# A change to a kernel

A Trainium2 kernel in raw Bass. Each change is traced through the code before it is run; then its result is given, and at the end why.

## The inputs

From the reference program:

~~~python
D_MODEL = 1024
BATCH = 1
SEQ = 256
DEPTH = 2
GRID_W = 64
CTX_LEN = 256
ROPE_BASE = 10000.0
EPS = 1e-6
N_MOD = 6
N_EVEN = (DEPTH + 1) // 2
N_ODD = DEPTH // 2
ATTN_BLK = 128
CONV_W = 4
CONV_PAD = (2, 1)
MLA_HEADS = 8
MLA_NOPE = 64
MLA_ROPE = 32
MLA_QK = MLA_NOPE + MLA_ROPE
MLA_V = 64
MLA_Q_RANK = 384
MLA_KV_RANK = 256
LRU_WIDTH = 512
LRU_BLOCKS = 8
LRU_BLOCK_DIM = LRU_WIDTH // LRU_BLOCKS
LRU_C = 8.0
AB_IN = MLA_Q_RANK + MLA_KV_RANK + MLA_ROPE + 2 * LRU_WIDTH
AB_OUT = MLA_HEADS * MLA_V + LRU_WIDTH
SWA_HEADS = 8
SWA_KV_HEADS = 2
SWA_HD = 64
WINDOW = 128
SSD_HEADS = 8
SSD_HD = 64
SSD_INNER = SSD_HEADS * SSD_HD
SSD_STATE = 128
SSD_GROUPS = 2
SSD_CHUNK = 128
SSD_CONV_DIM = SSD_INNER + 2 * SSD_GROUPS * SSD_STATE
CD_IN = SWA_HEADS * SWA_HD + 2 * SWA_KV_HEADS * SWA_HD + SSD_INNER + SSD_CONV_DIM + 2 * SSD_HEADS
CD_OUT = SWA_HEADS * SWA_HD + SSD_INNER
N_EXPERTS = 32
N_GROUPS = 4
EXPERTS_PER_GROUP = N_EXPERTS // N_GROUPS
TOP_K = 2
~~~

The reference program's inputs, by name, type and shape:

~~~text
x: float32 [1, 256, 1024]
c: float32 [1, 1024]
ctx: float32 [1, 256, 1024]
c_ctx: float32 [1024]
ada_w: float32 [2, 1024, 6144]
ada_b: float32 [2, 6144]
norm1_g: float32 [2, 1024]
norm2_g: float32 [2, 1024]
ab_w_in: float32 [1, 1024, 1696]
ab_w_out: float32 [1, 1024, 1024]
mla_q_norm_g: float32 [1, 384]
mla_w_q_up: float32 [1, 384, 768]
mla_kv_norm_g: float32 [1, 256]
mla_w_kv_up: float32 [1, 256, 1024]
mla_q_head_g: float32 [1, 96]
mla_k_head_g: float32 [1, 96]
lru_conv_w: float32 [1, 4, 512]
lru_conv_b: float32 [1, 512]
lru_w_a: float32 [1, 2, 8, 64, 64]
lru_b_a: float32 [1, 2, 512]
lru_w_x: float32 [1, 2, 8, 64, 64]
lru_b_x: float32 [1, 2, 512]
lru_lambda: float32 [1, 2, 512]
cd_w_in: float32 [1, 1024, 2320]
cd_w_out: float32 [1, 1024, 1024]
swa_q_head_g: float32 [1, 64]
swa_k_head_g: float32 [1, 64]
swa_sink: float32 [1, 8]
ssd_conv_w: float32 [1, 4, 1024]
ssd_conv_b: float32 [1, 1024]
ssd_a_log: float32 [1, 2, 8]
ssd_dt_bias: float32 [1, 2, 8]
ssd_d: float32 [1, 2, 8]
ssd_norm_g: float32 [1, 512]
router_w: float32 [1024, 32]
router_b: float32 [32]
moe_w_gate: float32 [2, 32, 1024, 512]
moe_w_up: float32 [2, 32, 1024, 512]
moe_w_down: float32 [2, 32, 512, 1024]
~~~

## The kernel

This version passes the check below. Parts that the changes do not touch are left out, as marked.

~~~python
import numpy as np
from contextlib import ExitStack
import concourse.bass as bass
from concourse import mybir
F32 = mybir.dt.float32
I32 = mybir.dt.int32
U32 = mybir.dt.uint32
ALU = mybir.AluOpType
ACT = mybir.ActivationFunctionType
AX = mybir.AxisListType
P = 128
D = 1024
# ... lines 13 to 15 left out
LT = SEQ // P
# ... lines 17 to 98 left out
class Modulation:
# ... lines 100 to 144 left out
    def load_tables(self, engine, done):
        i, Q = self.c.i, self.Q
        for q in range(Q):
# ... lines 148 to 152 left out
            for pair in range(len(self.scales) // 2):
                layer, ch = self.chunks[self.scales[2 * pair]]
                src = i[f"norm{ch // 6 + 1}_g"][layer].rearrange("(ch q n) -> q ch n", q=Q, n=P)[q]
                engine.dma_start(self.rows_of(self.gain, q, 2 * pair, 2 * pair + 2), src.partition_broadcast(2)).then_inc(done, 16)
# ... lines 157 to 422 left out
def project_lru_stage(c, m, w_in, md, ada_in):
    nc, i = c.nc, c.i
    S = c.sem
# ... lines 426 to 441 left out
        S(x) for x in ("log_a_ready", "tanh_ready", "a_ready", "root_in_ready", "root_ready", "lru_gate_gelu"))
# ... lines 443 to 635 left out
def mla_stage(c, m, md, ada_in, used, next_chunks):
    nc, i = c.nc, c.i
    S = c.sem
    lat_mean, lat_root, lat_norm, lat_turned, cq_t, ckv_t = (
        S(x) for x in ("latent_mean", "latent_root", "latent_normed", "latent_turned", "cq_turned_copied", "ckv_turned_copied"))
    up_squared, gains_set = S("up_squared"), S("gain_columns_set")
    up, up_out, mean_r, root_r, head_ready, head_turned, head_copied = (
        S(x) for x in ("up_product", "up_copied", "head_mean", "head_root", "head_ready", "head_turned", "head_t_copied"))
# ... lines 644 to 845 left out
def attention_stage(c, units, q_of, k_of, v_of, scale, dst_t, p, pt, sink=None, mask=None, sp_work=None, sp_end=None, md=None, out=None, store_rows=None, ada_in=None, freed=None, norm=None):
# ... lines 847 to 868 left out
    with nc.Block() as block:
# ... lines 870 to 902 left out
        def _(pe):
# ... lines 904 to 928 left out
            for j in range(pairs):
# ... lines 930 to 942 left out
                for part, a in enumerate(ada_after.get(j, ())):
# ... lines 944 to 989 left out
        def _(dve):
# ... lines 991 to 1020 left out
            for u in range(n):
# ... lines 1022 to 1032 left out
                if u % 2:
# ... lines 1034 to 1042 left out
                    for part, a in enumerate(ada_after.get(j, ())):
# ... lines 1044 to 1049 left out
YB = 4
# ... lines 1051 to 1054 left out
        self.after, self.left = after, left
# ... lines 1056 to 1075 left out
class MoE:
    def __init__(self, c, layer):
# ... lines 1078 to 1093 left out
        self.before = cut(c.scr, 320, 2, P)
# ... lines 1095 to 1101 left out
        self.which = c.scr[:, o + 192:o + 224].bitcast(U32).rearrange("p (t e) -> p t e", e=8)
# ... lines 1103 to 1111 left out
        self.prior, self.spare = c.scr[:, 1960:1992], c.scr[:, 1992:2024]
# ... lines 1113 to 1137 left out
        self.yb = [c.scr[j * MB:(j + 1) * MB, 1216:1216 + D] for j in range(YB)]
# ... lines 1139 to 1142 left out
        self.pair = cut(c.scr, 4096, NT, 2, D)
        self.last_rows = c.scr[:, 1216:1216 + D]
        self.scatter = [c.scr[:, at:at + P] for at in (0, P, 320, 320 + P)]
        self.rel, self.early, self.slot_f = cut(c.scr, 2832, YB, TOPK * NT), c.scr[:, 2864:2872], c.scr[:, 2872:2880]
        self.hit_all, self.spread_t = cut(c.ht_flat, 2 * D, TOPK * NT, YB, MB), cut(c.ht_flat, 3 * D, NT, P)
        self.gate = [c.ht[:, 0:4, s * LT * P:(s + 1) * LT * P] for s in range(2)]
def output_front_stage(c, m, tiles, ahead, out, sp_work):
    nc, nt = c.nc, m.nt
    S = c.sem
    product, taken = S("out_product"), S("out_added")
    means, roots, scaled, turned, ht_ready, ht_odd, h_ready = (
        S(x) for x in ("square_means", "roots_ready", "rows_scaled", "x_turned", "ht_ready", "ht_odd", "h_ready"))
    part_logits, part_copied, logits, scored, chosen, ranked, stacked = (
        S(x) for x in ("part_logits", "part_copied", "router_logits", "router_scores", "experts_chosen", "ranks", "ident_stacked"))
# ... lines 1157 to 1175 left out
    with nc.Block() as block:
# ... lines 1177 to 1329 left out
        def _(dve):
# ... lines 1331 to 1441 left out
            go(v.tensor_scalar(c.bound[0:1, NE + 1:NE + 2], places[0:1, 1, NE - 1:NE], -1.0 - YB, None, ALU.add))
# ... lines 1443 to 1513 left out
def experts_stage(c, m, used=()):
    nc, nt = c.nc, m.nt
    S = c.sem
    gathered, xt_ready, gu_first, gu_product, silu_r, hm_ready, hmt_ready, y_product, y_copied = (
        S(x) for x in ("rows_gathered", "rows_turned", "gate_up_first_half", "gate_up_product", "silu_ready", "hidden_ready", "hidden_turned",
                       "down_product", "block_out_copied"))
    rest_stored = S("last_blocks_stored")
    y_stored = [S(f"block_out_stored{j}") for j in range(YB)]
    hits, picked, moved_on = S("slot_hits"), S("rows_picked"), S("slots_moved_on")
    released, slots_known = S("slot_part_free"), S("slots_known")
    slots_cut, spread_made, spread_turned, weighed = S("late_slots_cut"), S("late_spread_made"), S("late_spread_turned"), S("first_rows_weighed")
# ... lines 1525 to 1534 left out
    def all_stored_but_one(engine):
        return bound(engine, NE + 1, NE - 1 - YB, last_block - 1 - YB)
    with nc.Block() as block:
        @block.sync
        def _(sp):
# ... lines 1540 to 1583 left out
            for j in range(1, YB):
# ... lines 1585 to 1589 left out
        def _(pool):
# ... lines 1591 to 1593 left out
            pool.wait_ge(rows_stored, YB)
            pool.wait_ge(slot_free, 1)
            for t in range(nt):
                for k in range(TOPK):
                    pool.indirect_dma_start(m.pair[:, t, k, :], None, c.sorted_out,
# ... lines 1599 to 1658 left out
        def _(act):
# ... lines 1660 to 1675 left out
                act.wait_ge(y_copied, b + 2)
                act.dma_start(c.sorted_out[bass.ds(b * MB, MB), :], m.yb[j]).then_inc(stored, 16)
            def weigh(t):
                act.wait_ge(rows_in[t], 32)
                nc.scalar.activation(m.pair[:, t, 0, :], m.pair[:, t, 0, :], ACT.Copy, scale=c.wsel[:, t:t + 1]).then_inc(weighed, 1)
            for j in range(YB):
                act.sem_inc(y_stored[j], 16)
            with act.Fori(0, quads) as r:
                for j in range(YB):
                    block_out(r * YB + j, j, y_stored[j], r * 16 + 16)
                act.sem_inc(rest_stored, 16 * YB)
            act.sem_inc(rest_stored, 16)
            act.wait_ge(y_stored[0], quads * 16 + 16)
            with act.Fori(quads * YB, but_one + 1) as b:
                block_out(b, 0, rest_stored, b * 16 + 16)
            for j in range(YB):
                b = but_one + (j + 1)
                gate(b)
                if j == YB - 1:
                    weigh(2)
                    weigh(3)
                if j == 0:
                    copy_out(b, j, rest_stored, b * 16 + 16)
                else:
                    copy_out(b, j, y_stored[j], quads * 16 + 16)
                if j == YB - 2:
                    weigh(0)
                    weigh(1)
        @block.vector
        def _(dve):
            v = nc.vector
            def begin_picks():
                dve.sem_inc(gathered, 1)
                dve.sem_inc(hits, 1)
                dve.sem_inc(picked, 1)
                v.tensor_scalar(m.cur, m.cur, float(-MB), None, ALU.add).then_inc(moved_on, 1)
                dve.wait_ge(moved_on, 1)
            def pick(n):
                v.tensor_tensor(m.hit, m.count.unsqueeze(1).unsqueeze(1).to_broadcast([P, 2, nt, MB]),
                                m.cur.unsqueeze(3).to_broadcast([P, 2, nt, MB]), ALU.is_equal).then_inc(hits, 1)
                dve.wait_ge(hits, n + 1)
                v.tensor_tensor(m.pick, m.hit[:, 0], m.hit[:, 1], ALU.add).then_inc(picked, 1)
                v.tensor_scalar(m.cur, m.cur, float(-MB), None, ALU.add).then_inc(moved_on, 1)
                dve.wait_ge(moved_on, n + 1)
            def turn_rows():
                turn_gathered(c, m).then_inc(xt_ready, 1)
            dve.sem_inc(xt_ready, 1)
            slots_of_rows(c, m)
            dve.sem_inc(slots_known, 1)
            def hidden(b):
                dve.wait_ge(silu_r, b + 1)
                v.tensor_tensor(m.hm, m.sg, c.ps[1][:, FQ:2 * FQ], ALU.mult).then_inc(hm_ready, 1)
                dve.wait_ge(hm_ready, b + 1)
                v.transpose(m.hmt, m.hm.rearrange("p (j k) -> p k j", k=DE // P)).then_inc(hmt_ready, 1)
                dve.wait_ge(gathered, b + 2)
                turn_rows()
                pick(b + 2)
            def spread_late_rows():
                step, go, wait = c.dve_chain.step, c.dve_chain.go, c.dve_chain.wait
                cur, C = m.cur.rearrange("p k t -> p (k t)"), TOPK * NT
                for g in range(YB):
                    go(v.tensor_scalar(m.rel[:, g, :], cur, float((2 - g) * MB), None, ALU.add))
                go(v.tensor_scalar(m.early, cur, -2.0 * MB, None, ALU.is_lt))
                go(v.tensor_copy(m.slot_f, c.slot[:]))
                wait()
                step(v.tensor_tensor(m.hit_all, m.count.unsqueeze(1).unsqueeze(1).to_broadcast([P, C, YB, MB]),
                                     m.rel.rearrange("p g c -> p c g").unsqueeze(3).to_broadcast([P, C, YB, MB]), ALU.is_equal))
                by_slot = m.hit_all.rearrange("p c g j -> p c (g j)")
                step(v.tensor_tensor(by_slot, by_slot, c.wsel[:].unsqueeze(2).to_broadcast([P, C, P]), ALU.mult))
                v.tensor_tensor(m.spread_t, by_slot[:, 0:NT, :], by_slot[:, NT:C, :], ALU.add).then_inc(spread_made, 1)
                go(v.tensor_tensor(c.wsel[:], c.wsel[:], m.early, ALU.mult))
                step(v.tensor_tensor(m.slot_f, m.slot_f, m.early, ALU.mult))
                step(v.tensor_copy(c.slot[:], m.slot_f))
                dve.sem_inc(slots_cut, 1)
            begin_picks()
            pick(1)
            but_one = all_stored_but_one(dve)
            with dve.Fori(0, but_one + 1) as b:
                hidden(b)
            spread_late_rows()
# ... lines 1756 to 1764 stand in the diff
def add_early_rows(c, m, t):
    step, v = c.dve_chain.step, c.nc.vector
    y0, y1 = m.pair[:, t, 0, :], m.pair[:, t, 1, :]
    y0_k = y0.rearrange("p (k n) -> p k n", n=LT * P)
    step(v.scalar_tensor_tensor(y0, y1, c.wsel[:, NT + t:NT + t + 1], y0, ALU.mult, ALU.add))
    step(v.tensor_tensor(y0_k, y0_k, m.gate[t // LT], ALU.mult))
    step(v.tensor_tensor(c.x[:, t, :], c.x[:, t, :], y0, ALU.add))
def experts_sum_stage(c, m, out):
    nc, nt = c.nc, m.nt
    S = c.sem
    gathered, xt_ready, gu_first, gu_product, silu_r, hm_ready, hmt_ready, y_product = (
        S(x) for x in ("rows_gathered", "rows_turned", "gate_up_first_half", "gate_up_product", "silu_ready", "hidden_ready", "hidden_turned", "down_product"))
    hits, picked, moved_on, released = S("slot_hits"), S("rows_picked"), S("slots_moved_on"), S("slot_part_free")
    slots_known, weights_wide, cleared = S("slots_known"), S("weights_wide_copied"), S("block_sums_cleared")
    matched, spread_ready, col_moved, gated = S("slots_matched"), S("weights_spread"), S("slot_col_moved"), S("block_out_gated")
    half_added, added = S("half_block_added"), S("block_added")
    copied, stored = [S(f"sums_copied{t}") for t in range(nt)], S("out_stored")
    last_block = MAXB[m.layer]
    FQ, DQ = DE // CB, D // CB
    ROUNDS = NE // RING
    def bound(engine, e, low, high):
        at = slice(e, e + 1) if isinstance(e, int) else bass.ds(e, 1)
        return engine.value_load(c.bound[0:1, at], min_val=low, max_val=high)
    def total(engine):
        return bound(engine, NE, NE, last_block)
    with nc.Block() as block:
        @block.sync
        def _(sp):
            spare = range(RING, RING + len(m.spare_down))
            def refill(place, j):
                end = bound(sp, place - (RING - 1), 1, last_block)
                e = place if isinstance(place, int) and place in spare else bound(sp, place + (NE + 2), 0, NE - 1)
                if isinstance(place, int) and place == RING:
                    for half in range(2):
                        sp.wait_ge((gu_first, gu_product)[half], end)
                        sp.sem_inc(released, 1)
                        load_gate_up_half(c, m, sp, e, j, half, m.gu_in[j])
                    return
                sp.wait_ge(gu_product, end)
                sp.sem_inc(released, 1)
                if isinstance(place, int) and place == NE - 1:
                    for half in range(2):
                        load_gate_up_half(c, m, sp, e, j, half, m.last_gu_in[half])
                else:
                    load_gate_up(c, m, sp, e, j)
            def refill_down(place, before, j):
                end = bound(sp, before + 1, 1, last_block)
                e = bound(sp, place + (NE + 2), 0, NE - 1)
                sp.wait_ge(y_product, end)
                sp.sem_inc(released, 1)
                if isinstance(place, int) and place == NE - 1:
                    for half in range(2):
                        load_half(c, m, sp, e, j, "moe_w_down", half, m.last_down_in[half])
                else:
                    load_matrix(c, m, sp, e, j, "moe_w_down")
            for place in range(RING, 2 * RING):
                refill(place, place - RING)
                refill_down(place + RING if place in spare else place, place - RING, place - RING)
            for place in range(2 * RING, 3 * RING):
                refill(place, place - 2 * RING)
                if place - RING not in spare:
                    refill_down(place, place - RING, place - 2 * RING)
            with sp.Fori(3, ROUNDS) as r:
                for j in range(RING):
                    refill(r * RING + j, j)
                    refill_down(r * RING + j, (r - 1) * RING + j, j)
            for place in range(ROUNDS * RING, NE):
                refill(place, place % RING)
                refill_down(place, place - RING, place % RING)
            for t in range(nt):
                sp.wait_ge(copied[t], 2)
                sp.dma_start(out[0, t * P:(t + 1) * P, :], c.x[:, t, :]).then_inc(stored, 16)
            sp.wait_ge(stored, 16 * nt)
        @block.tensor
        def _(pe):
            def gather():
                gather_rows(c, m, m.pick, range(nt)).then_inc(gathered, 1)
            def spread_slots():
                pe.wait_ge(slots_known, 1)
                for k in range(TOPK):
# ... lines 1845 to 2028 left out
def combine_project_ssd_stage(c, mo, m, prefetch, w_in, load_wo, used):
    nc, i = c.nc, c.i
    S = c.sem
# ... lines 2032 to 2040 left out
        S(x) for x in ("mod_columns_in", "eps_set", "square_means", "roots_ready", "rows_scaled", "x_turned", "ht_even", "ht_odd"))
# ... lines 2042 to 2047 left out
        S(x) for x in ("xs_turned", "xs_copied", "cumulated", "cb_product", "cb_masked", "row_broadcast", "exponent_ready", "decay_ready",
                       "mixer_ready", "pair_done", "y_done"))
    y_mean, y_root, y_sq, consts = S("y_mean"), S("y_root"), S("y_squares"), S("ones_set")
    kb_ready, to_end_ready, xdt_end, b_turned, b_copied, state_product, state_out, c_ready = (
        S(x) for x in ("kb_ready", "decay_to_end", "inputs_to_end", "b_turned", "b_copied", "state_product", "state_copied", "c_scaled"))
# ... lines 2053 to 2055 left out
        S(x) for x in ("head_mean", "head_root", "head_ready", "head_turned", "head_t_copied", "queries_copied"))
# ... lines 2057 to 2087 left out
    with nc.Block() as block:
        @block.sync
        def _(sp):
            row = (mo.layer + 1) * NMOD * D
# ... lines 2092 to 2123 left out
        def _(pe):
# ... lines 2125 to 2224 left out
            for t in LATE_ORDER:
                for half in range(2):
                    nc.tensor.matmul(c.ps[LATE_BANKS[t][half]][:], mo.scatter[t], mo.last_rows[:, half * BANK:(half + 1) * BANK],
# ... lines 2228 to 2299 left out
                h, d = head_of(n)
                e, row = m.e[n % 6], c.ps[1 + n % 4][:, 0:SEQ]
                off = slice(P, SEQ) if d == 0 else slice(0, P)
                act.wait_ge(e_in, 2 * n + 2)
                nc.scalar.activation(e[:, d, off], row[:, off], ACT.Exp, bias=m.kb[:, d, column(n):column(n) + 1])
                nc.scalar.activation(e[:, LT, :], row, ACT.Exp)
                nc.scalar.activation(m.diagonal[n % 6], m.diagonal[n % 6], ACT.Exp).then_inc(e_exp, 1)
            def square(t):
                act.wait_ge(added, t + 1)
                nc.scalar.activation(c.h[:, t, :], c.x[:, t, :], ACT.Square, scale=D ** -0.5, accum_out=sum_sq[:, t:t + 1]).then_inc(means, 1)
            def root(s):
                act.wait_ge(means, (s + 1) * LT)
                of_stream = sum_sq[:, s * LT:(s + 1) * LT]
                nc.scalar.activation(of_stream, of_stream, ACT.Sqrt, bias=norm_eps).then_inc(roots, 1)
            def evict(s):
                for b in (0, 2):
                    act.wait_ge(turned, 4 * s + b + 1)
                    for k in (2 * b, 2 * b + 1):
                        last = nc.scalar.activation(c.ht[:, k, s * W:(s + 1) * W], c.bank(4 + b, 2, W)[:, k % 2, :], ACT.Identity,
                                                    bias=modcol[:, s, 0, k:k + 1], scale=modcol[:, s, 1, k:k + 1])
                    last.then_inc(act_evicted, 1)
            act.wait_ge(eps_set, 1)
            nc.scalar.activation(c.stat[:, NT + 1:NT + 2], norm_eps, ACT.Sqrt)
            square(0)
            square(1)
            root(0)
            act.wait_ge(cols_in, 16 * len(streams))
            evict(0)
            square(2)
            square(3)
            root(1)
            evict(1)
            act.wait_ge(steps_in, 32)
            nc.scalar.activation(m.alog, m.alog, ACT.Exp).then_inc(a_exp, 1)
            act.wait_ge(dt_e, 1)
            nc.scalar.activation(m.sp[0], m.sp[0], ACT.Exp).then_inc(dt_exp, 1)
            for t in range(LT):
                act.wait_ge(product, done(QUERY + t))
                nc.scalar.activation(m.q[:, t, :], c.ps[bank_of(QUERY + t)][:], ACT.Copy).then_inc(q_out, 1)
            for j in range(8):
                n = wide(j)
                act.wait_ge(product, XBC + j + 1)
                nc.scalar.activation(m.xbp[:, j, 0:n, 2:2 + SEQ], c.bank(bank_of(XBC + j), 2, SEQ)[:, 0:n], ACT.Copy).then_inc(out_a, 1)
                act.wait_ge(conv_r, j + 1)
                nc.scalar.activation(m.u[:, j, 0:n * SEQ], m.u[:, j, 0:n * SEQ], ACT.Silu).then_inc(u_ready, 1)
                if j == 1:
                    act.wait_ge(mean_r, 1)
                    nc.scalar.activation(ss, ss, ACT.Sqrt).then_inc(root_r, 1)
                if j in (5, 6):
                    copy_input(2 * (j - 5))
                    copy_input(2 * (j - 5) + 1)
            act.wait_ge(kb_ready, 1)
            nc.scalar.activation(m.to_end, m.kb[:, LT:, :], ACT.Exp).then_inc(to_end_ready, 1)
            def copy_heads(b):
                act.wait_ge(head_turned, b + 1)
                src = c.bank(5, 4, P)
                if b < 2:
                    dst = m.kt[:, :, 2 * b * P:(2 * b + 2) * P].rearrange("p h (t n) -> p t h n", t=2)
                    src = src.rearrange("p (t h) n -> p t h n", t=2)
                else:
                    dst = m.qt[:, :, (b - 2) * P:(b - 1) * P]
                nc.scalar.activation(dst, src, ACT.Copy).then_inc(head_copied, 1)
            copy_heads(0)
            act.wait_ge(b_turned, 1)
            nc.scalar.activation(m.b_t, c.bank(2, 2, LT, P), ACT.Copy).then_inc(b_copied, 1)
            for j in range(4):
                act.wait_ge(product, GATE + j + 1)
                nc.scalar.activation(m.z[:, j, :], c.ps[bank_of(GATE + j)][:, 0:SEQ], ACT.Silu).then_inc(out_a, 1)
                if j < 2:
                    copy_heads(j + 1)
            copy_heads(3)
            for n in range(NS):
                decay(n)
            for j in range(4):
                act.wait_ge(y_done, j + 1)
                nc.scalar.activation(m.sq[:, j, :], m.y[:, j, :], ACT.Square).then_inc(y_sq, 1)
            act.wait_ge(y_mean, 1)
            nc.scalar.activation(m.root, c.ps[5][:, 0:SEQ], ACT.Sqrt, bias=m.eps, scale=1.0 / SI).then_inc(y_root, 1)
        @block.vector
        def _(dve):
# ... lines 2380 to 2386 stand in the diff
                dve.wait_ge(scattered, n)
                return v.tensor_tensor(rows, c.bank(LATE_BANKS[t][half], 2, LT * P), mo.gate[t // LT][:, 2 * half:2 * half + 2, :], ALU.mult)
            def add(t):
                for half in range(2):
                    cols = slice(half * BANK, (half + 1) * BANK)
                    step(take(t, half))
                    last = v.tensor_tensor(c.x[:, t, cols], c.x[:, t, cols], late(t)[:, cols], ALU.add)
                last.then_inc(added, 1)
            def scale(s):
                of_stream = sum_sq[:, s * LT:(s + 1) * LT]
                dve.wait_ge(roots, s + 1)
                step(v.reciprocal(of_stream, of_stream))
                for t in range(s * LT, (s + 1) * LT):
                    v.tensor_scalar(c.h[:, t, :], c.x[:, t, :], sum_sq[:, t:t + 1], None, ALU.mult).then_inc(scaled, 1)
            def evict(s):
                for b in (1, 3):
                    dve.wait_ge(turned, 4 * s + b + 1)
                    for k in (2 * b, 2 * b + 1):
                        last = v.tensor_scalar(c.ht[:, k, s * W:(s + 1) * W], c.bank(4 + b, 2, W)[:, k % 2, :],
                                               modcol[:, s, 1, k:k + 1], modcol[:, s, 0, k:k + 1], ALU.mult, ALU.add)
                    last.then_inc(dve_evicted, 1)
            v.memset(norm_eps, EPS).then_inc(eps_set, 1)
            add(0)
            add(1)
            go(take(3, 0))
            step(take(3, 1))
            dve.sem_inc(tile_taken, 1)
# ... lines 2414 to 2419 stand in the diff
            scale(1)
            evict(1)
            for u in range(NT):
                dve.wait_ge(product, done(u))
                v.tensor_copy(m.dt[:, u, :], c.ps[bank_of(u)][:, KV:KV + 2 * SH]).then_inc(out_v, 1)
                v.tensor_copy(m.kv[:, u, :], c.ps[bank_of(u)][:, 0:KV]).then_inc(out_v, 1)
            dve.wait_ge(out_v, 2 * NT)
            dve.wait_ge(steps_in, 32)
            step(v.tensor_tensor(m.dt[:, :, :], m.dt[:, :, :], m.bias.unsqueeze(1).to_broadcast([P, NT, 2 * SH]), ALU.add))
            softplus_head(c, m.dt[:, :, :], m.sp[0])
            dve.sem_inc(dt_e, 1)
            dve.wait_ge(dt_exp, 1)
            softplus_tail(c, m.dt[:, :, :], *m.sp)
            dve.wait_ge(a_exp, 1)
            step(v.tensor_scalar(m.alog, m.alog, -1.0, None, ALU.mult))
            step(v.tensor_tensor(m.a[:, :, :], m.dt[:, :, :], m.alog.unsqueeze(1).to_broadcast([P, NT, 2 * SH]), ALU.mult))
            dve.sem_inc(a_ready, 1)
            dve.wait_ge(side, SMALL)
            step(v.tensor_tensor(m.d2[:, 0, :], m.d2[:, 0, :], m.d2[:, 1, :], ALU.add))
            pairs = m.d2[:, 0, :].rearrange("p (j half) -> p half j", half=2)
            go(v.tensor_copy(m.d_col[0:HD, :], pairs[0:HD, 0, :]))
            go(v.tensor_copy(m.d_col[HD:P, :], pairs[HD:P, 1, :]))
            dve.wait_ge(pads, 1)
            k_rows = m.kv[:, :, 0:KVH * HD].rearrange("p t (h f) -> p t h f", h=KVH)
            q_rows = m.q.rearrange("p t (h f) -> p (t h) f", h=NH)
            def square_keys():
                sq = m.work[:, 0:NT * KVH * HD]
                step(v.tensor_tensor(sq.rearrange("p (t h f) -> p t h f", t=NT, h=KVH), k_rows, k_rows, ALU.mult))
                step(v.tensor_reduce(ss_k, sq.rearrange("p (n f) -> p n f", f=HD), AX.X, ALU.add))
            def square_queries():
                dve.wait_ge(q_out, LT)
                sq = m.work.rearrange("p (n f) -> p n f", f=HD)
                step(v.tensor_tensor(sq, q_rows, q_rows, ALU.mult))
                step(v.tensor_reduce(ss_q, sq, AX.X, ALU.add))
                v.tensor_scalar(ss, ss, 1.0 / HD, EPS, ALU.mult, ALU.add).then_inc(mean_r, 1)
            def turn_pairs(rows, t, heads):
                t1, t2 = (m.work[:, j * 256:j * 256 + heads * 32].rearrange("p (h a f) -> p h a f", h=heads, a=2) for j in range(2))
                rope(c, rows, m.rope[:, 0, t], m.rope[:, 1, t], t1, t2, heads, HD // 4)
            def norm_keys():
                dve.wait_ge(root_r, 1)
                step(v.reciprocal(ss, ss))
                by_row = ss_k.rearrange("p (t h) -> p t h", t=NT).unsqueeze(3).to_broadcast([P, NT, KVH, HD])
                step(v.tensor_tensor(k_rows, k_rows, by_row, ALU.mult))
                for t in range(NT):
                    step(v.tensor_tensor(k_rows[:, t], k_rows[:, t], m.kg.unsqueeze(1).to_broadcast([P, KVH, HD]), ALU.mult))
                for t in range(LT):
                    turn_pairs(k_rows[:, t], t, KVH)
                dve.sem_inc(head_ready, 1)
            def scale_queries():
                step(v.tensor_tensor(q_rows, q_rows, ss_q.unsqueeze(2).to_broadcast([P, LT * NH, HD]), ALU.mult))
                step(v.tensor_tensor(q_rows, q_rows, m.qg.unsqueeze(1).to_broadcast([P, LT * NH, HD]), ALU.mult))
            def turn_queries(t):
                turn_pairs(q_rows[:, t * NH:(t + 1) * NH], t, NH)
                dve.sem_inc(head_ready, 1)
            def starts():
                dve.wait_ge(cum_r, 1)
                acc = c.ps[0][:, 0:NT * 2 * SH].rearrange("p (t h) -> p t h", t=NT)
                step(v.tensor_scalar(m.kb[:, 0:LT, :], acc[:, 0:LT, :], -1.0, None, ALU.mult))
                step(v.tensor_tensor(m.kb[:, LT:, :], acc[:, LT:, :], m.a[:, LT:, :], ALU.subtract))
                dve.sem_inc(kb_ready, 1)
            between = (square_queries, None, norm_keys, scale_queries, lambda: turn_queries(0), lambda: turn_queries(1), starts, None)
            square_keys()
            for j in range(8):
                dve.wait_ge(out_a, j + 1)
                conv_channels(c, m.u, m.xbp, j, [c.cols_cd[:, 8 * w + j:8 * w + j + 1] for w in range(4)], c.cols_cd[:, 32 + j:33 + j], 4, wide(j))
                dve.sem_inc(conv_r, 1)
                if between[j]:
                    between[j]()
            def mask_grams(g):
                dve.wait_ge(gram, g + 1)
                for d in range(2):
                    go(v.tensor_tensor(m.cb[:, d, g, 0:LT, :], c.bank(1 + 2 * g, 2, SEQ), m.tri[:, 2 * d:2 * d + 2, :], ALU.mult))
                c.dve_chain.wait()
                dve.sem_inc(gram_out, 1)
            mask_grams(0)
            dve.wait_ge(xs_copied, NT)
            dve.wait_ge(to_end_ready, 1)
            step(v.tensor_tensor(m.dt_end, m.dt[:, LT:, :], m.to_end, ALU.mult))
            def weigh_inputs(s, steps):
                for d in range(2):
# ... lines 2500 to 2543 left out
def program(nc, ins, outs):
    with ExitStack() as ctx:
# ... lines 2546 to 2553 left out
        mo = MoE(c, 0)
# ... lines 2555 to 2564 left out
        used = c.done_semaphores([*mo.semaphores, *late_in])
# ... lines 2566 to 2570 left out
        after = {NH // 2 * (u // 2 + 1) + 2 + u % 2: (u, range(KC)) for u in range(2 * (NT - 1))}
        out = Output(c, 0, everyone, after, [(u, range(KC)) for u in range(2 * (NT - 1), 2 * NT)], m.wo, (m.attn_t, m.gr), 9120, (1344, 3072), wo_in)
        units = [(h, t, 0 if t < LT else LT) for t in everyone for h in range(NH)]
        attention_stage(c, units, lambda h, t: m.qt[0:QK, h, t * P:(t + 1) * P], lambda h: m.kt[0:QK, h, :],
                        lambda h, k: m.v[:, k, h * VD:(h + 1) * VD], QK ** -0.5, m.attn_t, m.p, m.pt, sp_work=loads, sp_end=lambda sp: load_expert(c, mo, sp, 0, 0), md=last, out=out, store_rows=store_rows, ada_in=last_in,
                        norm=(mo, [(0, 2), (1, 4)], lambda t: c.h[:, t, :], len(units) - 3))
        def first_weights(sp):
            load_matrix(c, mo, sp, 2, 2, "moe_w_down")
            load_matrix(c, mo, sp, 1, 1, "moe_w_down")
        used = c.done_semaphores([*mo.semaphores, wo_in, out.gate_in])
        output_front_stage(c, mo, everyone, 2, out, first_weights)
        experts_stage(c, mo, used)
# ... lines 2583 to 2586 left out
        done_moe, mo = mo, MoE(c, 1)
# ... lines 2588 to 2591 left out
        combine_project_ssd_stage(c, done_moe, m, first_chunks, w_in, load_wo, c.done_semaphores([*w_in, wo_in, *mo.semaphores]))
        def loads(sp):
            load_expert(c, mo, sp, 0, 0)
            load_matrix(c, mo, sp, 1, 1, "moe_w_down")
            load_matrix(c, mo, sp, 2, 2, "moe_w_gate")
            load_spare_down(c, mo, sp, RING + 1)
        attn_half, scan_half = range(4), range(4, KC)
        after = {0: (2, scan_half), 1: (3, scan_half), 2: (0, scan_half), 3: (1, scan_half), 5: (0, attn_half), 6: (1, attn_half)}
# ... lines 2600 to 2603 left out
        attention_stage(c, units, lambda h, t: m.qt[half_of(h), h // 2, t * P:(t + 1) * P], lambda h: m.kt[half_of(h), h // (NH // KVH), :],
                        lambda h, k: m.kv[:, k, KVH * HD + h // (NH // KVH) * HD:KVH * HD + (h // (NH // KVH) + 1) * HD],
                        HD ** -0.5, m.attn_t, m.p, m.pt, sink=m.sink, mask=lambda t: (1 - t, m.far[:, t, :]), sp_work=loads, out=out,
                        freed=(4, lambda sp: load_matrix(c, mo, sp, 1, 1, "moe_w_up")),
                        norm=(mo, [(0, 6)], lambda t: c.ht_flat[:, 3072:3072 + D], len(units) - 1))
        def first_weights(sp):
            load_matrix(c, mo, sp, 2, 2, "moe_w_up")
        output_front_stage(c, mo, range(LT), 1, out, first_weights)
        experts_sum_stage(c, mo, outs["out"])
# ... lines 2613 to 2648 left out
~~~

## The check

Each version is built for the chip and then run in the instruction-level simulator with its race detector on. The run must end, and the outputs must be finite and agree with the reference within bounds. A version can fail by a data race, a semaphore race, a deadlock, NaN or inf, wrong values, a read of memory that it has not written, or a refusal by the build. The simulator fills memory that was never written with NaN and refuses most reads of bytes that still belong to an earlier tile.

## Change 1, to the kernel above

~~~diff
--- before.py
+++ after.py
@@ -1756,9 +1756,10 @@
             dve.wait_ge(m.gate_in, 16 * (nt // LT))
             for j in range(YB):
                 hidden(but_one + (j + 1))
-                for t in {YB - 2: (0, 1), YB - 1: (2,)}.get(j, ()):
-                    dve.wait_ge(weighed, t + 1)
-                    add_early_rows(c, m, t)
+                if j == YB - 2:
+                    for t in range(LT):
+                        dve.wait_ge(weighed, t + 1)
+                        add_early_rows(c, m, t)
             dve.wait_ge(spread_turned, 1)
             for t in range(nt):
                 v.tensor_copy(m.scatter[t], c.bank(4, nt, P)[:, t, :])
@@ -2380,7 +2381,7 @@
             step, go, v = c.dve_chain.step, c.dve_chain.go, nc.vector
             KV = 2 * KVH * HD
             def late(t):
-                return mo.pair[:, min(t, 2), int(t == 3), :]
+                return c.h[:, t, :]
             def take(t, half):
                 n = 2 * LATE_ORDER.index(t) + half + 1
                 rows = late(t)[:, half * BANK:(half + 1) * BANK].rearrange("p (k n) -> p k n", n=LT * P)
@@ -2414,6 +2415,7 @@
             scale(0)
             dve.wait_ge(cols_in, 16 * len(streams))
             evict(0)
+            add_early_rows(c, mo, 2)
             add(2)
             add_early_rows(c, mo, 3)
             v.tensor_tensor(c.x[:, 3, :], c.x[:, 3, :], late(3), ALU.add).then_inc(added, 1)
~~~

### Trace

1. The diff, hunk by hunk.
 - `experts_stage`, vector: the table `{YB - 2: (0, 1), YB - 1: (2,)}` becomes `if j == YB - 2` with `range(LT)`. It touches `weighed`, `m.pair`, `c.x` and the DVE chain.
 - `late(t)`: the target moves from `mo.pair[:, min(t, 2), int(t == 3), :]` to `c.h[:, t, :]`.
 - `combine_project_ssd_stage`, vector: `add_early_rows(c, mo, 2)` is inserted between `evict(0)` and `add(2)`. It touches `pair[:, 2]`, `c.wsel[:, NT + 2]`, `gate[1]` and `c.x[:, 2]`.

2. The experts loop. YB = 4 and LT = 256/128 = 2, so at j = 2 the DVE waits `weighed` >= 1 and then >= 2, and handles tiles 0 and 1 as before. ACT issues `weigh(0)` and `weigh(1)` at its j = 2, after `copy_out`. At j = 3 ACT runs `gate(b)`, `weigh(2)`, `weigh(3)`, `copy_out`. `weighed` still ends at 4, and no remaining wait asks for more than 2. There is no hang here.

3. What did the removed wait `weighed` >= 3 also order? After the loop the DVE writes `m.scatter[t]` at `c.scr` columns 0, 128, 320 and 448. ACT work up to `gate` at j = 3 is still ordered by `dve.wait_ge(silu_r, b + 1)` in `hidden`. Only `weigh(2)` itself and its `rows_in[2]` wait drop out. `weigh(2)` touches `pair[:, 2, 0]` and `c.wsel[:, 2]`. `pair` starts at column 4096, clear of scatter, and `wsel` is not written after `spread_late_rows`. Nothing later in that block needed the wait.

4. Are the tile 2 inputs complete when combine reads them? ACT executes `act.wait_ge(rows_in[t], 32)`, which covers both k rows, and then scales slot 0, all inside the experts block. Combine is a later `nc.Block()`. Tile 3 reaches `add_early_rows(c, mo, 3)` by exactly this route: `weighed` = 4 has no DVE wait. Tile 2 precedes it on ACT, so the block boundary that orders tile 3 orders tile 2 too.

5. Does something destroy `pair[:, 2]` before the new call? `cut(c.scr, 4096, NT, 2, D)` puts tile 2 at 8192 to 10240. In the old `late`, tiles 0 and 1 used `pair[0, 0]` and `pair[1, 0]`, tile 2 used `pair[2, 0]`, and tile 3 used `pair[2, 1]`. The old tile 3 rows sat in 9216 to 10240 from `take(3, ...)` until the last add. Left unchanged, the old `take(3)` would overwrite y1 before `add_early_rows(2)`; the second hunk moves that write to `c.h[:, 3]`. Any loads gated on `tile_taken` or `added` already had to avoid 8192 to 10240 until this point. The loads themselves are left out.

6. The gate. `gate[1]` is `c.ht[:, 0:4, 256:512]`. `evict(0)` writes columns 0 to W; `add(2)`, already after it, reads `gate[1]` in `take`, so stream 0 eviction leaves it intact. `evict(1)` on either engine needs `turned` for stream 1, after `scale(1)`, after `root(1)`, after `square(2)` and `square(3)`, hence after `added` = 4. The new read is closed by that chain.

7. `c.h` against ACT. `add(0)`: `take(0, half)` writes `c.h[:, 0]`, the add reads it, and the second half's add increments `added` to 1. `square(0)` waits `added` >= 1 and then overwrites `c.h[:, 0]` with its squares. Tile 1 is the same at 2. `scale(0)` writes `c.h[:, 0]` and `[:, 1]` only after `roots` >= 1.

8. Does `c.h[:, 3]` survive? It is written by `take(3, 0)` and `take(3, 1)`, with a chain wait, and read at the final add. Between these, `scale(0)` touches tiles 0 and 1; `square(2)` touches tile 2, after `added` = 3; `square(3)` waits for 4, which the final add produces. Stream 0 turning is fed by `scaled` tiles 0 and 1. No printed writer reaches tile 3 early.

9. Shape and legality: `c.h[:, t, :]` is D wide, like `c.x[:, t, :]`. A half of 512 rearranges to 2 x 256, matching the PSUM and gate operands. `take` has one PSUM input and one SBUF input, within the limit of one PSUM tensor input in the Trainium skill's PSUM page.

10. DVE neighbours. The Trainium skill's VectorE page warns that same-engine read-after-write is unsafe without a semaphore. All three instructions in `add_early_rows` use `step`, so `c.x[:, 2]` has settled before `add(2)` reads it; its takes are stepped too. Each of the early and late contributions enters `c.x[:, 2]` once, in the old order.

11. Forecast: the riskiest new access is the early write of `c.h[:, 3]`, closed by `act.wait_ge(added, t + 1)` in `square`. The moved `pair[:, 2]` read is closed by the new `late`. What remains is unprinted use of `c.h` at the stage's start. A pass is expected.

Verdict before the run: it passes the check (chance of passing: 87 in 100).

### Result

The version passed the check. It also gave the right result on a Trainium2 chip.

## Why change 1 passed

A near version failed with a data race:

~~~text
RaceCondition: Single-core race (core 0)
WRITE(sb_scratch) without proper synchronization with prior op WRITE(sb_scratch) which is DVE instruction #824, but this WRITE is only synchronized with DVE instructions through #823.
Prior Instruction I-6479 : DVE TensorTensor wait:S[late_rows_scattered_192]>=5 out=[dt.float32@sb_scratch_set+7168:[[15360, 128], [1, 512]]] in=[dt.float32@bank1_set:[[512, 128], [1, 512]], dt.float32@sb_ht_set+256:[[4096, 128], [512, 2], [1, 256]]] op=AluOpType.mult  update:S[dve_chain_2]++1
[cut]
~~~

From that version to this one:

~~~diff
--- before.py
+++ after.py
@@ -2382,5 +2382,5 @@
             KV = 2 * KVH * HD
             def late(t):
-                return mo.pair[:, t % LT, t // LT, :]
+                return c.h[:, t, :]
             def take(t, half):
                 n = 2 * LATE_ORDER.index(t) + half + 1
~~~

The riskiest spot is the new home of the late rows. `late(t)` now returns `c.h[:, t, :]`, so no `take` writes into `mo.pair` any more.

The near version used `mo.pair[:, t % LT, t // LT, :]`. For t = 3 that is tile 1, slot 1. With `pair` at 4096 the offset is 4096 + 3 x 1024 = 7168, the offset in the message. The wait for 5 and the gate at `sb_ht_set+256` also fit `take(3, 0)`. A second write to scratch was ordered only through DVE #823, one short of this `take`, #824. Likely #823 is the last add of `add(1)`, whose `added` count frees the rows of tiles 0 and 1. The second write is cut from the message and its code is left out.

In `c.h` the rows are safe from the printed writers. `square(t)` overwrites `c.h[:, t, :]` only after `act.wait_ge(added, t + 1)`, and `scale(0)` writes only tiles 0 and 1, after `roots`. Because `late` has also left `pair[:, 2]`, both rows of tile 2 survive until `add_early_rows(c, mo, 2)`, whose steps finish before `add(2)`.

The rule, from the message: a write to reused scratch must be ordered after every earlier write there. The near version's result on a chip is not run.

The trace in hindsight. The forecast was right. Steps 5, 7 and 8 decided it: leaving `pair` keeps tile 2's rows, and the `added` waits protect the new place. Step 5 shows why tile 3 must leave `pair[:, 2]`, but does not ask whether tiles 0 and 1 of `pair` are reused; the near run shows that at least tile 1, slot 1 is. Step 6 places stream 1 eviction after `scale(1)` through tensor-engine lines that are left out, and step 5 leaves the loads into scratch unseen. Step 11's doubt about use of `c.h` at the start of the stage is settled for this version by the pass, and the right result on the chip agrees.

To carry over. When temporary rows move to another buffer, check for each tile which semaphore count releases the old and the new place, and whether the last write there comes before that count.
